# Earlier loading of the first down-projection weight slices after each fast FFN group, with the closing splits on ScalarE and VectorE rearranged

A Trainium2 kernel in raw Bass, reviewed for correctness before it was run.

## The reference

~~~python
import jax, jax.numpy as jnp
from jax import lax
import numpy as np
D_MODEL = 1024
BATCH = 1
SEQ = 512
DEPTH = 1
DEC_BATCH = 8
DEC_SEQ = 4
PAST_LEN = 4096
PAGE_SIZE = 128
MIX_WIDTH = D_MODEL
GROUP_W = MIX_WIDTH // 4
D_FF = 2816
NORM_EPS = 1e-6
A_CONV = 3
A_COLS = 3 * GROUP_W
B_CONV = 31
B_LN_EPS = 1e-5
B_COLS = 2 * GROUP_W
C_HEAD = 64
C_HEADS = GROUP_W // C_HEAD
C_DECAY_LORA = 32
C_A_LORA = 32
C_V_LORA = 16
C_G_LORA = 64
C_GN_EPS = 64e-5
C_COLS = 3 * GROUP_W + C_DECAY_LORA + C_A_LORA + C_G_LORA
POOL_WINDOWS = (2, 4, 8, 16)
POOL_GROUPS = len(POOL_WINDOWS)
POOL_GW = GROUP_W // POOL_GROUPS
POOL_BUF = max(POOL_WINDOWS) - 1
D_COLS = GROUP_W
IN_COLS = A_COLS + B_COLS + C_COLS + D_COLS
kernel_name = 'hymba_style_conv_rwkv7_pool_macaron_decoder_step'
def rmsnorm(x, g):
    xf = x.astype(jnp.float32)
    y = xf * lax.rsqrt(jnp.mean(xf * xf, axis=-1, keepdims=True) + NORM_EPS)
    return (y * g.astype(jnp.float32)).astype(x.dtype)
def layernorm(x, g, b, eps):
    xf = x.astype(jnp.float32)
    mu = jnp.mean(xf, axis=-1, keepdims=True)
    var = jnp.mean(jnp.square(xf - mu), axis=-1, keepdims=True)
    return ((xf - mu) * lax.rsqrt(var + eps) * g + b).astype(x.dtype)
def swiglu(x, w_gate, w_up, w_down):
    return (jax.nn.silu(x @ w_gate) * (x @ w_up)) @ w_down
def causal_dwconv(u, buf, w):
    K, C = w.shape
    z = jnp.concatenate([buf.astype(u.dtype), u], axis=1)
    y = lax.conv_general_dilated(z, w[:, None, :].astype(u.dtype), window_strides=(1,),
                                 padding='VALID', dimension_numbers=('NWC', 'WIO', 'NWC'),
                                 feature_group_count=C)
    return y, z[:, -(K - 1):]
def wkv7_scan(S0, r, w, k, v, kk, a):
    def step(S, inp):
        r_t, w_t, k_t, v_t, kk_t, a_t = inp
        sa = jnp.einsum('bhij,bhj->bhi', S, -kk_t)
        S = (S * w_t[:, :, None, :] + sa[..., None] * (kk_t * a_t)[:, :, None, :]
             + v_t[..., None] * k_t[:, :, None, :])
        return S, jnp.einsum('bhij,bhj->bhi', S, r_t)
    xs = tuple(jnp.moveaxis(t, 1, 0) for t in (r, w, k, v, kk, a))
    S, ys = lax.scan(step, S0, xs)
    return jnp.moveaxis(ys, 0, 1), S
def rwkv7_mixer(pc, shift, S0, W, l, v_first):
    f32 = jnp.float32
    B, T, _ = pc.shape
    prev = jnp.concatenate([shift[:, None, :].astype(pc.dtype), pc[:, :-1]], axis=1)
    xm = pc + (prev - pc) * W['c_mu'][l]
    new_shift = pc[:, -1]
    o1 = GROUP_W; o2 = 2 * GROUP_W; o3 = 3 * GROUP_W
    o4 = o3 + C_DECAY_LORA; o5 = o4 + C_A_LORA
    r, k, v, wl, al, gl = jnp.split(xm, [o1, o2, o3, o4, o5], axis=-1)
    w_log = -jax.nn.softplus(-(W['c_w0'][l] + jnp.tanh(wl) @ W['c_w2'][l]).astype(f32)) - 0.5
    decay = jnp.exp(-jnp.exp(w_log))
    a = jax.nn.sigmoid((W['c_a0'][l] + al @ W['c_a2'][l]).astype(f32))
    g = jax.nn.sigmoid(gl) @ W['c_g2'][l]
    if l == 0:
        v_first = v
    else:
        vg = jax.nn.sigmoid(W['c_v0'][l - 1] + (v @ W['c_v1'][l - 1]) @ W['c_v2'][l - 1])
        v = v + (v_first - v) * vg
    heads = lambda t: t.astype(f32).reshape(B, T, C_HEADS, C_HEAD)
    kk = heads(k * W['c_k_k'][l])
    kk = kk * lax.rsqrt(jnp.maximum(jnp.sum(kk * kk, axis=-1, keepdims=True), 1e-24))
    k = k.astype(f32) * (1.0 + (a - 1.0) * W['c_k_a'][l].astype(f32))
    rh, kh, vh, ah, wh = heads(r), heads(k), heads(v), heads(a), heads(decay)
    y, S = wkv7_scan(S0.astype(f32), rh, wh, kh, vh, kk, ah)
    mu = jnp.mean(y, axis=-1, keepdims=True)
    var = jnp.mean(jnp.square(y - mu), axis=-1, keepdims=True)
    yn = ((y - mu) * lax.rsqrt(var + C_GN_EPS)).reshape(B, T, GROUP_W)
    yn = yn * W['c_ln_g'][l].astype(f32) + W['c_ln_b'][l].astype(f32)
    bonus = jnp.sum(rh * kh * W['c_r_k'][l].astype(f32), axis=-1, keepdims=True) * vh
    out = (yn + bonus.reshape(B, T, GROUP_W)) * g.astype(f32)
    return out.astype(pc.dtype), new_shift, S.astype(S0.dtype), v_first
def pool_mixer(u, buf, d_w, d_scale, past_len):
    f32 = jnp.float32
    B, T, C = u.shape
    z = jnp.concatenate([buf.astype(u.dtype), u], axis=1)
    zf = z.astype(f32)
    cs = jnp.concatenate([jnp.zeros((B, 1, C), f32), jnp.cumsum(zf, axis=1)], axis=1)
    pos = past_len + jnp.arange(T, dtype=jnp.int32)
    outs = []
    for gi, win in enumerate(POOL_WINDOWS):
        c0, c1 = gi * POOL_GW, (gi + 1) * POOL_GW
        s = (cs[:, POOL_BUF + 1:POOL_BUF + 1 + T, c0:c1]
             - cs[:, POOL_BUF + 1 - win:POOL_BUF + 1 - win + T, c0:c1])
        cnt = jnp.minimum(pos + 1, win).astype(f32)
        outs.append(s / cnt[None, :, None] - zf[:, POOL_BUF:, c0:c1])
    diff = jnp.stack(outs, axis=2)
    y = jnp.einsum('btgc,gcd->btgd', diff, d_w.astype(f32)).reshape(B, T, C) * d_scale.astype(f32)
    return y.astype(u.dtype), z[:, -POOL_BUF:]
def token_mixing(h, st, W, l, v_first, past_len):
    conv_a, conv_b, shift_c, wkv_c, pool_d = st
    proj = h @ W['w_in'][l]
    pa, pb, pc, pd = jnp.split(proj, [A_COLS, A_COLS + B_COLS, A_COLS + B_COLS + C_COLS], axis=-1)
    a_h, a_b, a_c = jnp.split(pa, 3, axis=-1)
    a_conv, new_conv_a = causal_dwconv(a_c * a_h, conv_a, W['a_conv_w'][l])
    y_a = a_b * a_conv
    b_val, b_gate = jnp.split(pb, 2, axis=-1)
    b_conv, new_conv_b = causal_dwconv(b_val * jax.nn.sigmoid(b_gate), conv_b, W['b_conv_w'][l])
    y_b = jax.nn.silu(layernorm(b_conv + W['b_conv_b'][l], W['b_ln_g'][l], W['b_ln_b'][l], B_LN_EPS))
    y_c, new_shift_c, new_wkv_c, v_first = rwkv7_mixer(pc, shift_c, wkv_c, W, l, v_first)
    y_d, new_pool_d = pool_mixer(pd, pool_d, W['d_w'][l], W['d_scale'][l], past_len)
    y = jnp.concatenate([y_a, y_b, y_c, y_d], axis=-1) @ W['w_out'][l]
    return y, (new_conv_a, new_conv_b, new_shift_c, new_wkv_c, new_pool_d), v_first
def run_trunk(x, states, W, past_len):
    v_first = None
    new = [[], [], [], [], []]
    for l in range(DEPTH):
        f1 = swiglu(rmsnorm(x, W['ffn1_pre_g'][l]), W['ffn1_w_gate'][l], W['ffn1_w_up'][l], W['ffn1_w_down'][l])
        x = x + 0.5 * rmsnorm(f1, W['ffn1_post_g'][l])
        st = tuple(s[l] for s in states)
        y, nst, v_first = token_mixing(rmsnorm(x, W['mix_pre_g'][l]), st, W, l, v_first, past_len)
        x = x + rmsnorm(y, W['mix_post_g'][l])
        f2 = swiglu(rmsnorm(x, W['ffn2_pre_g'][l]), W['ffn2_w_gate'][l], W['ffn2_w_up'][l], W['ffn2_w_down'][l])
        x = x + 0.5 * rmsnorm(f2, W['ffn2_post_g'][l])
        for lst, s in zip(new, nst):
            lst.append(s)
    return x, [jnp.stack(s) for s in new]
def setup_inputs(seed: int = 0) -> dict:
    key = jax.random.key(seed)
    ks = iter(jax.random.split(key, 64))
    f32 = jnp.float32
    def nrm(shape, scale):
        return scale * jax.random.normal(next(ks), shape, f32)
    def gain(shape):
        return 1.0 + 0.05 * jax.random.normal(next(ks), shape, f32)
    def unif(shape, lo, hi):
        return jax.random.uniform(next(ks), shape, f32, lo, hi)
    D, F, G = D_MODEL, D_FF, GROUP_W
    return {
        'x_prompt': nrm((BATCH, SEQ, D), 1.0),
        'x_sample': nrm((DEC_BATCH, DEC_SEQ, D), 1.0),
        'state_conv_a': nrm((DEPTH, DEC_BATCH, A_CONV - 1, G), 1.0),
        'state_conv_b': nrm((DEPTH, DEC_BATCH, B_CONV - 1, G), 0.5),
        'state_shift_c': nrm((DEPTH, DEC_BATCH, C_COLS), 1.0),
        'state_wkv_c': nrm((DEPTH, DEC_BATCH, C_HEADS, C_HEAD, C_HEAD), 0.3),
        'state_pool_d': nrm((DEPTH, DEC_BATCH, POOL_BUF, G), 1.0),
        'ffn1_pre_g': gain((DEPTH, D)),
        'ffn1_post_g': gain((DEPTH, D)),
        'ffn1_w_gate': nrm((DEPTH, D, F), D ** -0.5),
        'ffn1_w_up': nrm((DEPTH, D, F), D ** -0.5),
        'ffn1_w_down': nrm((DEPTH, F, D), F ** -0.5),
        'mix_pre_g': gain((DEPTH, D)),
        'mix_post_g': gain((DEPTH, D)),
        'w_in': nrm((DEPTH, D, IN_COLS), D ** -0.5),
        'w_out': nrm((DEPTH, MIX_WIDTH, D), MIX_WIDTH ** -0.5),
        'a_conv_w': nrm((DEPTH, A_CONV, G), A_CONV ** -0.5),
        'b_conv_w': nrm((DEPTH, B_CONV, G), B_CONV ** -0.5),
        'b_conv_b': nrm((DEPTH, G), 0.02),
        'b_ln_g': gain((DEPTH, G)),
        'b_ln_b': nrm((DEPTH, G), 0.02),
        'c_mu': unif((DEPTH, C_COLS), 0.0, 1.0),
        'c_w0': unif((DEPTH, G), -6.0, 0.0),
        'c_w2': nrm((DEPTH, C_DECAY_LORA, G), 0.1),
        'c_a0': nrm((DEPTH, G), 0.1),
        'c_a2': nrm((DEPTH, C_A_LORA, G), 0.1),
        'c_g2': nrm((DEPTH, C_G_LORA, G), C_G_LORA ** -0.5),
        'c_v0': nrm((DEPTH - 1, G), 0.1),
        'c_v1': nrm((DEPTH - 1, G, C_V_LORA), G ** -0.5),
        'c_v2': nrm((DEPTH - 1, C_V_LORA, G), 0.1),
        'c_k_k': 0.85 + nrm((DEPTH, G), 0.05),
        'c_k_a': 1.0 + nrm((DEPTH, G), 0.05),
        'c_r_k': nrm((DEPTH, C_HEADS, C_HEAD), 0.1),
        'c_ln_g': gain((DEPTH, G)),
        'c_ln_b': nrm((DEPTH, G), 0.02),
        'd_w': nrm((DEPTH, POOL_GROUPS, POOL_GW, POOL_GW), POOL_GW ** -0.5),
        'd_scale': 1.0 + nrm((DEPTH, G), 0.1),
        'ffn2_pre_g': gain((DEPTH, D)),
        'ffn2_post_g': gain((DEPTH, D)),
        'ffn2_w_gate': nrm((DEPTH, D, F), D ** -0.5),
        'ffn2_w_up': nrm((DEPTH, D, F), D ** -0.5),
        'ffn2_w_down': nrm((DEPTH, F, D), F ** -0.5),
    }
def reference(x_prompt, x_sample, state_conv_a, state_conv_b, state_shift_c, state_wkv_c, state_pool_d,
              ffn1_pre_g, ffn1_post_g, ffn1_w_gate, ffn1_w_up, ffn1_w_down,
              mix_pre_g, mix_post_g, w_in, w_out, a_conv_w, b_conv_w, b_conv_b, b_ln_g, b_ln_b,
              c_mu, c_w0, c_w2, c_a0, c_a2, c_g2, c_v0, c_v1, c_v2, c_k_k, c_k_a, c_r_k, c_ln_g, c_ln_b,
              d_w, d_scale, ffn2_pre_g, ffn2_post_g, ffn2_w_gate, ffn2_w_up, ffn2_w_down):
    W = dict(ffn1_pre_g=ffn1_pre_g, ffn1_post_g=ffn1_post_g, ffn1_w_gate=ffn1_w_gate,
             ffn1_w_up=ffn1_w_up, ffn1_w_down=ffn1_w_down, mix_pre_g=mix_pre_g, mix_post_g=mix_post_g,
             w_in=w_in, w_out=w_out, a_conv_w=a_conv_w, b_conv_w=b_conv_w, b_conv_b=b_conv_b,
             b_ln_g=b_ln_g, b_ln_b=b_ln_b, c_mu=c_mu, c_w0=c_w0, c_w2=c_w2, c_a0=c_a0, c_a2=c_a2,
             c_g2=c_g2, c_v0=c_v0, c_v1=c_v1, c_v2=c_v2, c_k_k=c_k_k, c_k_a=c_k_a, c_r_k=c_r_k,
             c_ln_g=c_ln_g, c_ln_b=c_ln_b, d_w=d_w, d_scale=d_scale, ffn2_pre_g=ffn2_pre_g,
             ffn2_post_g=ffn2_post_g, ffn2_w_gate=ffn2_w_gate, ffn2_w_up=ffn2_w_up, ffn2_w_down=ffn2_w_down)
    Bp = x_prompt.shape[0]
    dt = x_prompt.dtype
    p_states = (jnp.zeros((DEPTH, Bp, A_CONV - 1, GROUP_W), dt),
                jnp.zeros((DEPTH, Bp, B_CONV - 1, GROUP_W), dt),
                jnp.zeros((DEPTH, Bp, C_COLS), dt),
                jnp.zeros((DEPTH, Bp, C_HEADS, C_HEAD, C_HEAD), state_wkv_c.dtype),
                jnp.zeros((DEPTH, Bp, POOL_BUF, GROUP_W), dt))
    y_prompt, p_new = run_trunk(x_prompt, p_states, W, 0)
    s_states = (state_conv_a, state_conv_b, state_shift_c, state_wkv_c, state_pool_d)
    y_sample, s_new = run_trunk(x_sample, s_states, W, PAST_LEN)
    new_conv_a_p, new_conv_b_p, new_shift_c_p, new_wkv_c_p, new_pool_d_p = p_new
    new_conv_a_s, new_conv_b_s, new_shift_c_s, new_wkv_c_s, new_pool_d_s = s_new
    return (y_prompt, y_sample,
            new_conv_a_p, new_conv_b_p, new_shift_c_p, new_wkv_c_p, new_pool_d_p,
            new_conv_a_s, new_conv_b_s, new_shift_c_s, new_wkv_c_s, new_pool_d_s)
_drawn_inputs = setup_inputs
def setup_inputs(seed=0):
    import zlib
    import numpy as np
    out = dict(_drawn_inputs(seed))
    spreads = {}
    factors = {'b_conv_b': 4.788,
     'b_ln_g': 3.538,
     'b_ln_b': 21.526,
     'c_ln_g': 5.127,
     'c_ln_b': 27.356,
     'ffn2_post_g': 3.645,
     'd_scale': 2.769}
    for name, (base, spread) in spreads.items():
        noise = np.random.default_rng([zlib.crc32(name.encode()), seed]).standard_normal(out[name].shape)
        drawn = base * np.exp(spread * noise) if base else spread * noise
        out[name] = __import__('jax').numpy.asarray(drawn.astype(out[name].dtype))
    for name, factor in factors.items():
        out[name] = (out[name] * factor).astype(out[name].dtype)
    return out
~~~

## The kernel before

This version passed the check below.

Parts that the change does not touch are left out, as marked.

~~~python
import numpy as np
from contextlib import ExitStack
import concourse.bass as bass
from concourse import mybir
F32 = mybir.dt.float32
F32R = mybir.dt.float32r
ALU = mybir.AluOpType
ACT = mybir.ActivationFunctionType
MUL, ADD, SUB = ALU.mult, ALU.add, ALU.subtract
P = 128
D = 1024
KD = D // P
NP_, NB, NT = 512, 8, 4
NS = NB * NT
N = NP_ + NS
H = N // 2
HP = NP_ - H
F = 2816
FT = F // P
GROUPS = ((0, 6), (6, 8), (14, 8))
G = 256
C = 64
NC_ = NP_ // C
LEVELS = (1, 2, 4, 8, 16, 32)
CD = float(np.exp(-0.5))
POOLW = (2, 4, 8, 16)
CONVB = 31
LORA, K0, K1, R0, R1, V0, V1, DD0, DD1, BV0, BV1, BG0, BG1, AC0, AC1, AH0, AH1, AB0, AB1 = range(19)
IN_TILES = (16, 12, 13, 10, 11, 14, 15, 17, 18, 6, 7, 8, 9, 4, 5, 0, 1, 2, 3)
NIN = len(IN_TILES)
C_TILE = (6, 2, 3, 0, 1, 4, 5)
PCOL = {}
# ... lines 33 to 38 left out
NPAR = _n
CCOL = {}
# ... lines 41 to 45 left out
NCON = _n
LORAW = 256
SCOL = {}
# ... lines 49 to 52 left out
NSTA = _n
# ... lines 54 to 81 left out
def program(nc, a, o):
    with ExitStack() as ctx:
        sems = {}
        def S(name):
            if name not in sems:
                sems[name] = ctx.enter_context(nc.semaphore(name))
            return sems[name]
        def sb(name, shape, dt=F32):
            return ctx.enter_context(nc.sbuf_tensor(name, [P] + shape, dt))
        x = sb("x", [KD, N])
        XH = nc.sbuf_base + 31 & ~31
        xh, xl = sb("xh", [KD, N], F32R), sb("xl", [KD, N], F32R)
        RAW, SPL = 2, 4
        raw = sb("raw", [RAW, KD, P])
        WH = nc.sbuf_base + 31 & ~31
# ... lines 97 to 105 left out
        ARENA = nc.sbuf_base + 31 & ~31
        END = nc.sbuf_usable_end
# ... lines 108 to 119 left out
        TB = spots["ffn"]
# ... lines 121 to 124 left out
        seven = at("ffn", "seven", [2, 4, 4, H], F32R, offset=TB)
        raw2 = at("ffn", "raw2", [2, KD, P], offset=TB + 32 * 4 * H)
        qb = at("ffn", "qb", [2, N], offset=TB + 32 * 4 * H)
        qq = at("ffn", "qq", [4, H], offset=TB + 32 * 4 * H + 8 * N)
# ... lines 129 to 152 left out
        UB = spots["mix"]
        ub = at("mix", "ub", [2, 514 + 6 * NB])
        DW = 527 + 19 * NB
# ... lines 156 to 180 left out
        assert spots["wkv"] >= spots["mix"]
        s0t = at("wkv", "s0t", [2, NB, C])
        zb = at("wkv", "zb", [2, 542 + 34 * NB])
        spots["xh"], spots["xl"] = XH + 2 * 4 * N, XH + (KD + 2) * 4 * N
        qnak = at("xh", "qnak", [2, 2, 2, 2, NS])
        qnrb, qakr = qnak[:, :, :, 0], qnak[:, :, :, 1]
        qbkv = at("xh", "qbkv", [2, 2, P])
        qrhs = at("xh", "qrhs", [2, P])
        qtt = at("xh", "qtt", [2, 2, 2, NS])
        qex0 = at("xh", "qex0", [NB * C])
        assert spots["xh"] <= XH + 6 * 4 * N
        qnlv = at("xl", "qnlv", [2, 2, 2, NS])
        qxx = at("xl", "qxx", [2, 2, NS])
        qtu = at("xl", "qtu", [2, P])
        qs0 = at("xl", "qs0", [2, 2, NS])
        qex1 = at("xl", "qex1", [NB * C])
        qex2 = at("xl", "qex2", [NB * C])
        assert spots["xl"] <= XH + (KD + 6) * 4 * N
        ex = (qex0, qex1, qex2, tmp2[:, 0, 0:NB * C])
        ps = ctx.enter_context(nc.psum_tensor("ps", [P, 8, 512], F32))
        def pair(n):
            return ps[:, 2 * n:2 * n + 2, 0:H]
        def C_(name, n=P, k=0, rows=P):
            return con[0:rows, CCOL[name] + k:CCOL[name] + k + n]
        def par_(name, k):
            return par[:, PCOL[name] + k:PCOL[name] + k + 1]
        ident, ones, hb = C_("ident"), C_("ones"), C_("hb")
        hsel = hb.rearrange("p (h c) -> p h c", h=2)[:, :, 0]
        def halves(t):
            return t.rearrange("p (a b) -> p a b", a=2)
        block = ctx.enter_context(nc.Block())
        FFN_UNITS = 2 * GROUPS[0][1] + KD * len(GROUPS)
        MIX0 = FFN_UNITS
        FFN2 = MIX0 + NIN + KD + 1
        assert FFN_UNITS % 4 == 0 and FFN2 % 4 == 0
        SKIP = MIX0 + NIN
        def load(sp, u0, i, s, src, k):
            sp.wait_ge(S("w_lo"), i * 4 + (u0 + s + 1))
            sp.dma_start(raw[:, s % RAW, 0:k, :].rearrange("p k n -> p (k n)"), src).then_inc(S(f"w_full{s % RAW}"), 16)
        def split_hi(act, u0, i, s, k, skip=0):
            loads = (u0 + s) // RAW + 1 - (SKIP % RAW == s % RAW and u0 + s > SKIP)
            act.wait_ge(S(f"w_full{s % RAW}"), i * 32 + 16 * loads)
            act.wait_ge(S("unit_done"), i * 4 + (u0 + s + 1))
            act.activation(wh[:, s % 4, 0:k, :], raw[:, s % RAW, 0:k, :], ACT.Copy
                           ).then_inc(S("w_hi"), 1 + skip)
        def split_lo(dve, u0, i, s, k, skip=0):
            dve.wait_ge(S("w_hi"), i * 4 + (u0 + s + 1))
            dve.tensor_tensor(wl[:, s % 4, 0:k, :], raw[:, s % RAW, 0:k, :], wh[:, s % 4, 0:k, :].bitcast(F32), SUB
                              ).then_inc(S("w_lo"), 1 + skip)
        def split_ready(pe, u0, i, s):
            pe.wait_ge(S("w_lo"), i * 4 + (u0 + s + 1 + RAW))
        def unit_done(eng, u0, i, s):
            eng.wait_ge(S("unit_done"), i * 4 + (u0 + s + 1 + SPL))
        def product(pe, out, s, order, right_h, right_l, before=None, opens=True, closes=True, parts=(0, 1)):
            for j in order:
                if before:
                    before(j)
                for left, right in ((wh, right_h), (wh, right_l), (wl, right_h)):
                    first, final = left is wh and right is right_h, left is wl
                    for n in parts:
                        last = pe.matmul(out[:, n], left[:, s, j], right[:, j, n * H:n * H + H], start=first and opens and j == order[0],
                                         stop=final and closes and j == order[-1])
            return last
        def tok(t):
            return slice(128 * t, 128 * t + 128) if t < 4 else slice(N - 128, N)
        def window(t):
            n, j = divmod(t, 3)
            return slice(n * H + (0, P, H - P)[j], n * H + (0, P, H - P)[j] + P)
        def sums_pe(pe):
            pe.wait_ge(S("n_ssq"), 1)
            for t in range(6):
                m = pe.matmul(ps[:, 6, t:t + 1], a3[:, 0, window(t)], ones[:, 0:1], start=True, stop=True)
            m.then_inc(S("n_sum"), 1)
        def spread_root_pe(pe):
            pe.wait_ge(S("n_rec"), 1)
            for t in range(6):
                k, j = divmod(t, 3)
                wide = P if j < 2 else H - 2 * P
                last = pe.matmul(ps[:, 6 + k, P * j:P * j + wide], st[:, 2, t:t + 1].to_broadcast([P, P]),
                                 ident[:, P - wide:P], start=True, stop=True)
            last.then_inc(S("n_spread"), 1)
        def root_act(act):
            act.wait_ge(S("n_first"), 1)
            act.activation(st[:, 1, 0:6], st2[:, 0, 0:6], ACT.Sqrt, scale=1.0 / D, bias=C_("eps", 1)).then_inc(S("n_root"), 1)
        def rb_act(act):
            act.wait_ge(S("n_spread"), 1)
            act.activation(halves(rb[:]), pair(3), ACT.Copy).then_inc(S("n_rb"), 1)
        def stats_dve(dve):
            dve.wait_ge(S("n_sum"), 1)
# ... lines 270 to 285 left out
        def half_spread_pe(pe, n, h, second):
            pe.wait_ge(S("n_rec"), mark(n, h, second) + 1)
            src = st2[:, 3] if second else st[:, 2]
            for j in range(3):
                wide = P if j < 2 else H - 2 * P
                last = pe.matmul(ps[:, 4 + 2 * second + h, P * j:P * j + wide],
                                 src[:, 3 * h + j:3 * h + j + 1].to_broadcast([P, P]), ident[:, P - wide:P], start=True, stop=True)
            last.then_inc(S("n_spread"), 1)
        def half_root_act(act, n, h, second):
# ... lines 295 to 301 left out
        def half_rb_act(act, n, h, second):
            act.wait_ge(S("n_spread"), mark(n, h, second) + 1)
            act.activation((rb if second else rbp)[:, part_of(h)], ps[:, 4 + 2 * second + h, 0:H], ACT.Copy,
                           scale=0.5 if n == 1 and not second else 1.0).then_inc(S("n_rb"), 1)
        def half_rec_dve(dve, n, h, second):
# ... lines 307 to 324 left out
        def added(n):
            return 6 + 3 * (n // 2) if n else 0
        def squares_act(act, n, k, src, gain=None):
            if k:
                act.wait_ge(S("n_add"), added(n) + max(k - 2, 0))
            to = sq3[:, k % 2] if k else a3
            last = act.activation(to[:, 0], src, ACT.Square)
            if gain is not None:
                last = act.activation(to[:, 2], src, ACT.Square, scale=gain)
            last.then_inc(S("n_sq"), 1)
        def squares_dve(dve, n, k):
# ... lines 336 to 343 left out
        def cross_dve(dve, n, k):
            to = sq3[:, k % 2] if k else a3
            dve.scalar_tensor_tensor(to[:, 1], f[:, k], par_(f"g{n}", k), x[:, k], MUL, MUL).then_inc(S("n_x"), 1)
        def place_of(n, h, d):
            return 8 * (n // 2) + 4 * h + d - 4
# ... lines 349 to 381 left out
        def first_act(act):
            for k in range(KD):
                act.wait_ge(S(f"in_x{k}"), 16)
                act.activation(xh[:, k], x[:, k], ACT.Copy, scale=par_("g0", k)).then_inc(S("n_xh"), 1)
        def first_dve(dve, k):
            dve.wait_ge(S("n_xh"), k + 1)
            dve.scalar_tensor_tensor(xl[:, k], x[:, k], par_("g0", k), xh[:, k].bitcast(F32), MUL, SUB).then_inc(S("n_xl"), 1)
        def row(n, h, k):
            return KD + 16 * (n // 2) + 8 * h + k
# ... lines 391 to 398 left out
        def high_act(act, n, h, k):
            c = part_of(h)
            act.wait_ge(S("h_x_new"), row(n, h, k) + 1 - KD)
            act.activation(xh[:, k, c], x[:, k, c], ACT.Copy, scale=par_(f"g{n + 1}", k)).then_inc(S("n_xh"), 1)
        def low_dve(dve, n, h, k):
            c = part_of(h)
# ... lines 405 to 407 left out
        def rows_dve(dve, n, h, first, last):
# ... lines 409 to 413 left out
            if last == KD:
                low_dve(dve, n, h, KD - 1)
        def last_units_pe(pe, n, u0, first, order, right_h, right_l, free):
            for d in range(4, KD):
                split_ready(pe, u0, 0, first + d)
# ... lines 419 to 530 left out
        BY_POOL = (0, 1, 3, 4, 6)
# ... lines 532 to 596 left out
        def fast_sp(sp, q, g, u):
            f0, nf = GROUPS[g]
            with sp.Fori(0, nf // 2) as i:
                for s in range(2):
                    sp.wait_ge(S("f_lo"), i * 10 + (5 * (16 * q + f0 - FAST0 + s) + 5))
                    if s:
                        sp.wait_ge(S("w_lo"), u + RAW)
                    else:
                        sp.wait_ge(S("q_lo"), 8 * q + 8)
                    for k in range(2):
                        src = a[f"w_gu{q}"][bass.ds(i * 4 + (2 * f0 + 2 * s + k), 1)].rearrange("a p n -> p (a n)")
                        sp.dma_start(fast_raw(s, k).rearrange("p k n -> p (k n)"), src).then_inc(S(f"f_raw{s}"), 16)
        def fast_pool(pool, q, g):
            f0, nf = GROUPS[g]
            with pool.Fori(0, nf // 2) as i:
                for s in range(2):
                    n = 16 * q + f0 - FAST0 + s
                    gate, up = fast_raw(s, 0), fast_raw(s, 1)
                    landed(pool, q, g, i, s)
                    pool.wait_ge(S("f_lo"), i * 10 + (5 * n + 7))
                    pool.tensor_tensor(sum_(0), up[:, 0:4], up[:, 4:8], ADD).then_inc(S("f_sum"), 1)
                    pool.wait_ge(S("f_sum"), i * 8 + (16 * q + 16 + 4 * n + 1))
                    pool.tensor_tensor(sum_(1), sum_(0), gate[:, 0:4], SUB).then_inc(S("f_sum"), 1)
                    pool.wait_ge(S("f_lo"), i * 10 + (5 * n + 9))
                    pool.tensor_tensor(sum_(2), gate[:, 0:4], up[:, 0:4], SUB).then_inc(S("f_sum"), 1)
                    pool.wait_ge(S("f_sum"), i * 8 + (16 * q + 16 + 4 * n + 2))
                    pool.tensor_tensor(sum_(3), gate[:, 4:8], sum_(1), SUB).then_inc(S("f_sum"), 1)
        def fast_hi(act, q, g, i, s, k, u=None):
            n = 16 * q + GROUPS[g][0] - FAST0 + s
            if k in (1, 3):
                act.wait_ge(S("f_sum"), i * 8 + (16 * q + 16 + 4 * n + k + 1))
# ... lines 628 to 630 left out
            if u is not None:
                act.wait_ge(S("unit_done"), SPL + u - 4 + (1, 2, 2, 3, 4)[k])
            act.activation(left_to(wh, k), left_of(s, k), ACT.Copy).then_inc(S("f_hi"), 1)
        def fast_lo(dve, q, g, i, s, k):
            n = 16 * q + GROUPS[g][0] - FAST0 + s
            dve.wait_ge(S("f_hi"), i * 10 + (5 * n + k + 1))
            dve.tensor_tensor(left_to(wl, k), left_of(s, k), left_to(wh, k).bitcast(F32), SUB).then_inc(S("f_lo"), 1)
        def fast_pe(pe, q, g, i, s, dn):
            f0 = GROUPS[g][0]
            n = 16 * q + f0 - FAST0 + s
            pe.wait_ge(S("h_mul"), i * 2 + (FT * q + f0 + s + 1))
            pe.wait_ge(S("d_out"), 20 * q + dn + 2 * s + 2)
# ... lines 643 to 646 left out
            for m, (high, low) in enumerate(rights):
                pe.wait_ge(S("f_lo"), i * 10 + (10 + 5 * n + (1, 2, 2, 3, 4, 4, 5)[m]))
                if m == 0:
                    pe.wait_ge(S("q_lo"), 8 * q + 8)
                if m in (2, 4, 5, 6):
                    pe.wait_ge(S("f_copy"), i * 8 + (4 * n + {2: 1, 4: 3, 5: 2, 6: 4}[m]))
                out = fast_bank(s, (0, 1, 0, 2, 0, 1, 0)[m])
                hi, lo_ = slots(wh, m), slots(wl, m)
                for j in range(4):
                    for left, right in ((hi, high), (hi, low), (lo_, high)):
                        last = pe.matmul(out, left[:, j], right[:, j], start=m in (0, 1, 3) and j == 0 and left is hi and right is high,
                                         stop=j == 3 and left is lo_, skip_group_check=True)
                last.then_inc(S("f_done"), 1)
        def fast_copy(act, q, g, i, s, k):
            f0 = GROUPS[g][0]
            n = 16 * q + f0 - FAST0 + s
            act.wait_ge(S("f_done"), i * 14 + (7 * (n + 1) + (1, 2, 3, 5)[k]))
            if k == 0:
                act.wait_ge(S("h_mul"), i * 2 + (FT * q + f0 + s + 1))
            if k == 3:
                act.wait_ge(S("h_lo"), i * 2 + (FT * q + f0 + s + 1))
            to = (silu[:, s % 2, 0:H], five[s % 2][:], silu[:, s % 2, H:N], h32[:, s % 2, H:N])[k]
            act.activation(to, fast_bank(s, (0, 1, 0, 0)[k]), ACT.Copy).then_inc(S("f_copy"), 1)
        def fast_first(dve, q, g, i, s):
            n = 16 * q + GROUPS[g][0] - FAST0 + s
            dve.wait_ge(S("f_done"), i * 14 + (7 * (n + 1) + 4))
            dve.wait_ge(S("f_copy"), i * 8 + (4 * n + 1))
            dve.tensor_tensor(silu[:, s % 2, 0:H], fast_bank(s, 2), silu[:, s % 2, 0:H], ADD)
        def fast_gate(dve, q, g, i, s):
            n = 16 * q + GROUPS[g][0] - FAST0 + s
            dve.wait_ge(S("f_copy"), i * 8 + (4 * n + 4))
            dve.tensor_tensor(h32[:, s % 2, H:N], h32[:, s % 2, H:N], five[s % 2][:], ADD).then_inc(S("f_part"), 1)
            dve.wait_ge(S("f_done"), i * 14 + (7 * (n + 1) + 6))
            dve.tensor_tensor(silu[:, s % 2, H:N], fast_bank(s, 1), silu[:, s % 2, H:N], ADD).then_inc(S("gate"), 1)
        def fast_hidden(dve, q, g, i, s):
            f0 = GROUPS[g][0]
            n = 16 * q + f0 - FAST0 + s
            dve.wait_ge(S("silu"), i * 2 + (FT * q + f0 + s + 1))
            dve.wait_ge(S("f_part"), i * 2 + (n + 1))
            dve.tensor_tensor(h32[:, s % 2, H:N], silu[:, s % 2, H:N], h32[:, s % 2, H:N], MUL)
            dve.wait_ge(S("f_done"), i * 14 + (7 * (n + 1) + 7))
            dve.wait_ge(S("h_lo"), i * 2 + (FT * q + f0 + s + 1))
            dve.tensor_tensor(h32[:, s % 2, 0:H], silu[:, s % 2, 0:H], fast_bank(s, 0), MUL).then_inc(S("h_mul"), 1)
        def hidden_row(w, i, s):
            j = bass.ds(i * 2 + s, 1) if not isinstance(i, int) else slice(2 * i + s, 2 * i + s + 1)
            return w[:, j].rearrange("p a n -> p (a n)")
        def fast_hidden_hi(act, q, g, i, s):
            act.wait_ge(S("h_mul"), i * 2 + (FT * q + GROUPS[g][0] + s + 1 + 2))
            act.activation(hidden_row(hh, i, s), h32[:, s % 2], ACT.Copy).then_inc(S("h_hi"), 1)
        def fast_hidden_lo(dve, q, g, i, s):
            dve.wait_ge(S("h_hi"), i * 2 + (FT * q + GROUPS[g][0] + s + 1))
            dve.tensor_tensor(hidden_row(hl, i, s), h32[:, s % 2], hidden_row(hh, i, s).bitcast(F32), SUB).then_inc(S("h_lo"), 1)
        def fast_tile_act(act, q, g, i, s):
            fast_copy(act, q, g, i, s, 0)
            if s:
                fast_hidden_hi(act, q, g, i, s - 1)
            fast_hi(act, q, g, i, s + 1, 0)
            fast_copy(act, q, g, i, s, 1)
            fast_copy(act, q, g, i, s, 2)
            fast_hi(act, q, g, i, s + 1, 1)
            fast_hi(act, q, g, i, s + 1, 2)
            fast_copy(act, q, g, i, s, 3)
            fast_hi(act, q, g, i, s + 1, 3)
            silu_act(act, q, i, GROUPS[g][0], s)
            fast_hi(act, q, g, i, s + 1, 4)
        def fast_tile_dve(dve, q, g, i, s):
            if s:
                fast_hidden_lo(dve, q, g, i, s - 1)
            fast_lo(dve, q, g, i, s + 1, 0)
            fast_lo(dve, q, g, i, s + 1, 1)
            fast_first(dve, q, g, i, s)
            fast_lo(dve, q, g, i, s + 1, 2)
            fast_gate(dve, q, g, i, s)
            fast_lo(dve, q, g, i, s + 1, 3)
            fast_hidden(dve, q, g, i, s)
            fast_lo(dve, q, g, i, s + 1, 4)
        def slots_free(act, q, g, s):
            f0, nf = GROUPS[g]
            act.wait_ge(S("f_done"), 7 * (16 * q + f0 - FAST0 + nf) + (2, 4, 6, 7)[s])
            act.wait_ge(S("h_mul"), FT * q + f0 + nf - 1 + 1)
        def fast_act(act, q, g, u):
            f0, nf = GROUPS[g]
            for k in range(5):
                fast_hi(act, q, g, 0, 0, k, u)
            fast_tile_act(act, q, g, 0, 0)
            with act.Fori(0, nf // 2 - 1) as i:
                for s in (1, 2):
                    fast_tile_act(act, q, g, i, s)
            end = (q, g, nf // 2 - 1, 1)
            fast_copy(act, *end, 0)
            fast_hidden_hi(act, q, g, nf // 2 - 1, 0)
            fast_copy(act, *end, 1)
            fast_copy(act, *end, 2)
            for d in range(4):
                slots_free(act, q, g, d)
                split_hi(act, u, 0, d, nf)
                if d == 0:
                    fast_copy(act, *end, 3)
                if d == 1:
                    silu_act(act, q, nf // 2 - 1, f0, 1)
            fast_hidden_hi(act, *end)
        def fast_dve(dve, q, g, u, n):
            f0, nf = GROUPS[g]
            for k, d in enumerate((4, 5, None, 6, 7)):
                fast_lo(dve, q, g, 0, 0, k)
                if d and (g > 1 or d > 5):
                    down_dve(dve, q, u - KD, g - 1, d, n)
            fast_tile_dve(dve, q, g, 0, 0)
            with dve.Fori(0, nf // 2 - 1) as i:
                for s in (1, 2):
                    fast_tile_dve(dve, q, g, i, s)
            end = (q, g, nf // 2 - 1, 1)
            fast_hidden_lo(dve, q, g, nf // 2 - 1, 0)
            fast_first(dve, *end)
            split_lo(dve, u, 0, 0, nf)
            fast_gate(dve, *end)
            split_lo(dve, u, 0, 1, nf)
            fast_hidden(dve, *end)
            split_lo(dve, u, 0, 2, nf)
            split_lo(dve, u, 0, 3, nf)
            fast_hidden_lo(dve, *end)
        def rows_mul_dve(dve, q, k, plain):
            if plain and k:
                dve.wait_ge(S("q_act"), 8 * q + 4 + k)
                dve.wait_ge(S("q_lo"), 8 * q + 4 + k)
            elif plain or k:
                dve.wait_ge(S("f_sum"), 80 * q + (16 if plain else 4 * k))
            elif q:
                dve.wait_ge(S("out"), 6 * 16)
                dve.wait_ge(S("n_rb"), mark(3, 1, 1) + 1)
                dve.wait_ge(S("h_x_new"), 4 * KD)
            else:
                dve.wait_ge(S("n_rb"), 1)
            dve.scalar_tensor_tensor(qb[:, 0], x[:, k], par_(f"g{4 * q}", k), rb[:], MUL, MUL)
            dve.scalar_tensor_tensor(qb[:, 1], x[:, 4 + k], par_(f"g{4 * q}", 4 + k), rb[:], MUL, MUL).then_inc(S("q_row"), 1)
        def sums_hi_act(act, q, k):
            act.wait_ge(S("f_sum"), 80 * q + 4 * k + 4)
            act.activation(seven[:, 0, :, k], qq[:], ACT.Copy).then_inc(S("q_act"), 1)
        def sums_lo_dve(dve, q, k):
            dve.wait_ge(S("q_act"), 8 * q + k + 1)
            dve.tensor_tensor(seven[:, 1, :, k], qq[:], seven[:, 0, :, k].bitcast(F32), SUB).then_inc(S("q_lo"), 1)
        def rows_hi_act(act, q, k, u):
            act.wait_ge(S("q_row"), 8 * q + 4 + k + 1)
            act.wait_ge(S("unit_done"), SPL + u)
            act.activation(xh[:, k, 0:H], qb[:, 0, 0:H], ACT.Copy)
            act.activation(xh[:, 4 + k], qb[:, 1], ACT.Copy).then_inc(S("q_act"), 1)
        def rows_lo_dve(dve, q, k):
            dve.wait_ge(S("q_act"), 8 * q + 4 + k + 1)
            dve.tensor_tensor(xl[:, k, 0:H], qb[:, 0, 0:H], xh[:, k, 0:H].bitcast(F32), SUB)
            dve.tensor_tensor(xl[:, 4 + k], qb[:, 1], xh[:, 4 + k].bitcast(F32), SUB).then_inc(S("q_lo"), 1)
        def ffn_pool(pool, q, u0):
            done = S("f_sum")
            for k in range(4):
                pool.wait_ge(S("q_row"), 8 * q + k + 1)
                if k:
                    pool.wait_ge(S("q_lo"), 8 * q + k)
                b11, b12, b21, b22 = qb[:, 0, 0:H], qb[:, 0, H:N], qb[:, 1, 0:H], qb[:, 1, H:N]
                pool.tensor_tensor(qq[:, 0], b12, b11, SUB).then_inc(done, 1)
                pool.tensor_tensor(qq[:, 2], b22, b12, SUB).then_inc(done, 1)
                pool.wait_ge(done, 80 * q + 4 * k + 1)
                pool.tensor_tensor(qq[:, 1], b22, qq[:, 0], SUB).then_inc(done, 1)
                pool.wait_ge(done, 80 * q + 4 * k + 3)
                pool.tensor_tensor(qq[:, 3], b21, qq[:, 1], SUB).then_inc(done, 1)
            pool.wait_ge(S("unit_done"), SPL + u0 + 2 * GROUPS[0][1])
            for g in (1, 2):
                fast_pool(pool, q, g)
        def ffn_sp(sp, q, u0, begun=0):
            u = u0
            for g, (f0, nf) in enumerate(GROUPS):
                if g:
                    fast_sp(sp, q, g, u)
                    sp.wait_ge(S("f_lo"), 10 + 5 * (16 * q + f0 - FAST0 + nf))
                else:
                    with sp.Fori(begun, nf // 2) as i:
                        for s in range(4):
                            load(sp, u, i, s, a[f"w_gu{q}"][bass.ds(i * 4 + (2 * f0 + s), 1)].rearrange("a p n -> p (a n)"), KD)
                    u += 2 * nf
                with sp.Fori(0, 2) as i:
                    for s in range(4):
                        load(sp, u, i, s, a[f"w_d{q}_{g}"][bass.ds(i * 4 + s, 1)].rearrange("a p n -> p (a n)"), nf)
                u += KD
        def ffn_pe(pe, q, u0, n):
            u, dn = u0, 0
            def input_ready(j):
                pe.wait_ge(S("n_xl"), j + 1)
            for s in range(0 if q else 4):
                split_ready(pe, u, 0, s)
                if s == 3:
                    pe.wait_ge(S("n_rb"), 1)
                if s == 2:
                    product(pe, pair(s), s, range(KD // 2), xh, xl, closes=False)
                    spread_root_pe(pe)
                    product(pe, pair(s), s, range(KD // 2, KD), xh, xl, opens=False).then_inc(S("unit_done"), 1)
                    continue
                product(pe, pair(s), s, range(KD), xh, xl, input_ready if s == 0 else None).then_inc(S("unit_done"), 1)
                if s == 1:
                    pe.wait_ge(S("in_con"), 48)
                    sums_pe(pe)
            for g, (f0, nf) in enumerate(GROUPS):
                if g:
                    with pe.Fori(0, nf // 2) as i:
                        for s in range(2):
                            fast_pe(pe, q, g, i, s, dn)
                else:
                    with pe.Fori(1, nf // 2) as i:
                        for s in range(4):
                            split_ready(pe, u, i, s)
                            pe.wait_ge(S("h_mul"), i * 2 + (FT * q + f0 + s // 2 + 1))
                            pe.wait_ge(S("d_out"), 20 * q + dn + s + 1)
                            product(pe, pair(s), s, range(KD), xh, xl).then_inc(S("unit_done"), 1)
                    u += 2 * nf
                def hidden_ready(j):
                    pe.wait_ge(S("h_lo"), FT * q + f0 + j + 1 + 2)
                def down_free(d):
                    pe.wait_ge(S("d_out"), 20 * q + dn + d + 1)
                if g == 2:
# ... lines 863 to 868 left out
                    last_units_pe(pe, 4 * q + 1, u, 0, range(nf), hh, hl, down_free)
                    continue
                with pe.Fori(0, 2) as i:
                    for s in range(4):
                        split_ready(pe, u, i, s)
# ... lines 874 to 878 left out
                dn += KD
        def silu_act(act, q, i, f0, s):
            act.wait_ge(S("gate"), i * 2 + (FT * q + f0 + s + 1))
            act.activation(silu[:, s % 2], silu[:, s % 2], ACT.Silu).then_inc(S("silu"), 1)
# ... lines 883 to 896 left out
        def hidden_split_dve(dve, q, i, f0, s):
            dve.wait_ge(S("h_mul"), i * 2 + (FT * q + f0 + s + 1 + 2))
            j = bass.ds(i * 2 + s, 1) if not isinstance(i, int) else slice(2 * i + s, 2 * i + s + 1)
            one = "p a n -> p (a n)"
            dve.tensor_copy(hh[:, j].rearrange(one), h32[:, s % 2]).then_inc(S("h_hi"), 1)
            dve.wait_ge(S("h_hi"), i * 2 + (FT * q + f0 + s + 1))
            dve.tensor_tensor(hl[:, j].rearrange(one), h32[:, s % 2], hh[:, j].rearrange(one).bitcast(F32), SUB
                              ).then_inc(S("h_lo"), 1)
        def down_dve(dve, q, u, g, d, n):
# ... lines 906 to 916 left out
        def down_act(act, q, g, d, n):
            if g == 2:
                act.wait_ge(S("d_out"), 20 * q + 4 + 2 * KD + d + 1)
                squares_act(act, n, d, f[:, d], par_(f"g{n}", d) if n < 5 else None)
        def ffn_act(act, q, u0, n):
            u = u0
            if q == 0:
                for k in range(KD):
                    squares_act(act, 0, k, x[:, k])
            for g, (f0, nf) in enumerate(GROUPS):
                if g:
# ... lines 928 to 930 left out
                    for s in range(4, KD):
                        split_hi(act, u, 0, s, nf)
                        if g == 2 and s > 4:
                            down_act(act, q, g, s - 5, n)
                    if g == 2:
                        down_act(act, q, g, 3, n)
                    u += KD
                    continue
                for s in range(0 if q == 0 else 4, 4):
                    if s > 1:
# ... lines 941 to 959 left out
                u += KD
        def ffn_dve(dve, q, u0, n):
            u = u0
            if q == 0:
# ... lines 964 to 1017 left out
        OUT_D, OUT_A = 5, 4
# ... lines 1019 to 1131 left out
        NSTAGE = 13
        HOPS = {2: "in0", 3: "u0", 4: "s0", 5: "in1", 6: "u1", 7: "s1", 8: "y"}
        BESIDE = {(0, 2): "q0", (0, 3): "q1", (0, 4): "q2", (0, 5): "q3", (0, 6): "q4", (0, 7): "q5", (0, 12): "q6",
                  (1, 2): "q7", (1, 4): "q8", (1, 6): "q9", (1, 7): "w2", (2, 2): "w3", (2, 3): "x0", (2, 5): "x1",
                  (2, 4): "y0", (2, 6): "y1", (3, 3): "y2", (3, 5): "y3", (3, 11): "b_mean", (3, 12): "b_var"}
        STAGES = [(0, 0), (0, 1)]
# ... lines 1138 to 1142 left out
        FILL = {(0, 1): 4}
        for t in range(4):
            FILL.update({(t, s): n for s, n in zip((3, 5, 7, 9, 11), (3, 3, 3, 2, 3) if t < 3 else (4, 3, 3, 3, 0))})
        TURNS = [[], []]
# ... lines 1147 to 1181 left out
        HC = "p (h c) -> p h c"
# ... lines 1183 to 1308 left out
        def wkv_act(act, t, s):
# ... lines 1310 to 1312 left out
            for p in range(2):
                if s == 0:
                    act.activation(bv[:, t % 2, p].rearrange("p a b -> p (a b)"), done(p)[:, 0:3 * P], ACT.Copy).then_inc(S("r0"), 1)
                if s == 2:
                    act.activation(tt_[:, t % 2, p, 0], done(p)[:, 0:P].rearrange(HC, h=2), ACT.Copy).then_inc(S("r2"), 1)
                if s in (4, 6, 8, 10):
                    act.activation(tt_[:, t % 2, p].rearrange("p k h c -> p (k h c)"), done(p)[:, 0:2 * P], ACT.Copy).then_inc(S(f"r{s}"), 1)
                if s == 12:
                    act.activation(tf[:, p], done(p)[:, P:2 * P].rearrange(HC, h=2), ACT.Copy).then_inc(S("r12"), 1)
        yc = ar[:, :, 0, :]
        def chain_act(act, t, hop):
            k = t % 2
            two = "p (a b) -> p a b"
            if hop in ("in0", "in1"):
                c = int(hop[2])
                act.wait_ge(S("c_injob"), 2 * t + c + 1)
                act.activation(rhs[rows(c)], ps[rows(c), 4 + k, 0:256].rearrange(two, a=2), ACT.Copy).then_inc(S("c_in"), 1)
            if hop in ("u0", "u1"):
                c = int(hop[1])
                act.wait_ge(S("c_ujob"), 2 * t + c + 1)
                act.activation(uv[rows(c), k, :, c], ps[rows(c), 4 + k, 256:512].rearrange(two, a=2), ACT.Copy).then_inc(S("c_u"), 1)
            if hop in ("s0", "s1"):
                ch = 2 * t + int(hop[1])
# ... lines 1336 to 1341 left out
            if hop == "y":
                act.wait_ge(S("c_yjob"), t + 1)
                act.activation(yc[:, :, P * t:P * t + P], ps[:, 7, 0:256].rearrange(two, a=2), ACT.Copy).then_inc(S("y_out"), 1)
        def wkv_pool(pool, t, do):
            for s in range(NSTAGE):
# ... lines 1347 to 1396 left out
        DT = slice(NP_, N)
        TWO = "p (h c) -> p h c"
# ... lines 1399 to 1510 left out
        def q_act(act, step):
# ... lines 1512 to 1523 left out
            for p in range(2):
# ... lines 1525 to 1528 left out
                if step == "q3":
                    wait_q(act, 3, p)
                    act.activation(qs0[:, p], bank(("q", 3), p)[:, 0:2 * NS].rearrange("p (k t) -> p k t", k=2), ACT.Copy).then_inc(S("q3"), 1)
                if step == "q5":
                    wait_q(act, 5, p)
                    act.activation(qxx[0:NS, p], bank(("q", 5), p)[0:NS, 0:2 * NS].rearrange(TWO, h=2), ACT.Copy).then_inc(S("q5"), 1)
                if step == "q7":
                    wait_q(act, 7, p)
                    act.activation(qrhs[0:NS, p], bank(("q", 7), p)[0:NS, 0:P], ACT.Copy).then_inc(S("q7"), 1)
                if step == "q8":
                    wait_q(act, 8, p)
                    act.activation(qtu[0:NS, p], bank(("q", 8), p)[0:NS, 0:P], ACT.Copy).then_inc(S("q8"), 1)
                if step == "b_mean":
                    act.wait_ge(S("b_cen"), p + 1)
                    act.activation(tmp2[:, p], yb[:, p], ACT.Square).then_inc(S("b_sq"), 1)
            if step == "b_var":
                act.wait_ge(S("b_sum"), 1)
                act.activation(st[:, 1, 0:5], bank(("b", 1), 0)[:, 0:5], ACT.Sqrt, scale=1.0 / G, bias=C_("eps", 1, 1)).then_inc(S("b_dev"), 1)
        def spread_samples(pool, n, rows, src):
            sel = con[rows, CCOL["bsel"]:CCOL["bsel"] + 8].unsqueeze(2).to_broadcast([NS, NB, C])
            return pool.tensor_tensor(ex[n][rows].rearrange("p (b c) -> p b c", c=C), src.unsqueeze(1).to_broadcast([NS, NB, C]), sel, MUL)
# ... lines 1550 to 1614 left out
        Y_ORDER = (0, 1, 6, 7, 2, 3, 4, 5)
        y32 = (ya[:, 0], ya[:, 1], yb[:, 0], yb[:, 1], mixf[:, 4], mixf[:, 5], yd[:, 0], yd[:, 1])
        def split_y_hi(act, n):
            act.activation(xh[:, Y_ORDER[n]], y32[Y_ORDER[n]], ACT.Copy).then_inc(S("y_hi"), 1)
        def split_y_lo(dve, n):
            dve.wait_ge(S("y_hi"), n + 1)
            k = Y_ORDER[n]
            dve.tensor_tensor(xl[:, k], y32[k], xh[:, k].bitcast(F32), SUB).then_inc(S("y_lo"), 1)
        def mixer_pe(pe):
            A, B = pair(2), pair(3)
# ... lines 1625 to 1730 left out
        def mixer_act(act):
            for m in range(3, NIN + 2):
# ... lines 1733 to 1740 left out
                if m == 19:
                    for p in range(2):
                        act.wait_ge(S("d_map"), p + 1)
                        act.activation(halves(yd[:, p]), pair(2 + p), ACT.Copy, scale=par_("ds", p)).then_inc(S("d_out_y"), 1)
                if m == 3:
                    act.wait_ge(S("xm"), 1)
# ... lines 1747 to 1756 left out
                if m == 7:
                    for p in range(2):
                        act.wait_ge(S("lora"), 4 + p + 1)
                        act.activation(halves(gg[:, p]), pair(2 + p), ACT.Copy).then_inc(S("lora_out"), 1)
                    for p in range(2):
                        act.wait_ge(S("kkraw"), p + 1)
# ... lines 1763 to 1804 left out
        def mixer_dve(dve):
# ... lines 1806 to 1808 left out
            TAPS = [(k, p) for k in range(CONVB) for p in range(2)]
# ... lines 1810 to 2133 left out
OUTS = {"y": (P, KD, N), "o_a": (P, 2, 2 + 2 * NB), "o_b": (P, 2, 30 + 30 * NB), "o_shift": (P, 7, 1 + NB),
# ... lines 2135 to 2148 left out
def kernel(**inputs):
# ... lines 2150 to 2153 left out
    a = {n: nc.dram_tensor("in_" + n, v.shape, F32, kind="ExternalInput").ap() for n, v in arrays.items()}
    o = {n: nc.dram_tensor("out_" + n, s, F32, kind="ExternalOutput").ap() for n, s in OUTS.items()}
# ... lines 2156 to 2159 left out
~~~

## The change

After a fast gate/up group, the first four down-projection slices should arrive before the splits need them, instead of passing one by one through the two `raw` slots. Slices 0 and 1 go into `raw2`, which is free once the second-to-last fast tile has been split. Slices 2 and 3 go into `raw` as soon as the last tile has been split. `split_hi` and `split_lo` take the source buffer as an argument, and the last hidden split moves ahead of slice 3 so that TensorE gets its hidden rows sooner.

~~~diff
--- before.py
+++ after.py
@@ -216,17 +216,17 @@
         SKIP = MIX0 + NIN
         def load(sp, u0, i, s, src, k):
             sp.wait_ge(S("w_lo"), i * 4 + (u0 + s + 1))
             sp.dma_start(raw[:, s % RAW, 0:k, :].rearrange("p k n -> p (k n)"), src).then_inc(S(f"w_full{s % RAW}"), 16)
-        def split_hi(act, u0, i, s, k, skip=0):
+        def split_hi(act, u0, i, s, k, skip=0, src=raw):
             loads = (u0 + s) // RAW + 1 - (SKIP % RAW == s % RAW and u0 + s > SKIP)
             act.wait_ge(S(f"w_full{s % RAW}"), i * 32 + 16 * loads)
             act.wait_ge(S("unit_done"), i * 4 + (u0 + s + 1))
-            act.activation(wh[:, s % 4, 0:k, :], raw[:, s % RAW, 0:k, :], ACT.Copy
+            act.activation(wh[:, s % 4, 0:k, :], src[:, s % RAW, 0:k, :], ACT.Copy
                            ).then_inc(S("w_hi"), 1 + skip)
-        def split_lo(dve, u0, i, s, k, skip=0):
+        def split_lo(dve, u0, i, s, k, skip=0, src=raw):
             dve.wait_ge(S("w_hi"), i * 4 + (u0 + s + 1))
-            dve.tensor_tensor(wl[:, s % 4, 0:k, :], raw[:, s % RAW, 0:k, :], wh[:, s % 4, 0:k, :].bitcast(F32), SUB
+            dve.tensor_tensor(wl[:, s % 4, 0:k, :], src[:, s % RAW, 0:k, :], wh[:, s % 4, 0:k, :].bitcast(F32), SUB
                               ).then_inc(S("w_lo"), 1 + skip)
         def split_ready(pe, u0, i, s):
             pe.wait_ge(S("w_lo"), i * 4 + (u0 + s + 1 + RAW))
         def unit_done(eng, u0, i, s):
@@ -719,8 +719,10 @@
             fast_gate(dve, q, g, i, s)
             fast_lo(dve, q, g, i, s + 1, 3)
             fast_hidden(dve, q, g, i, s)
             fast_lo(dve, q, g, i, s + 1, 4)
+        def down_from(s):
+            return raw2 if s < 2 else raw
         def slots_free(act, q, g, s):
             f0, nf = GROUPS[g]
             act.wait_ge(S("f_done"), 7 * (16 * q + f0 - FAST0 + nf) + (2, 4, 6, 7)[s])
             act.wait_ge(S("h_mul"), FT * q + f0 + nf - 1 + 1)
@@ -737,15 +739,16 @@
             fast_hidden_hi(act, q, g, nf // 2 - 1, 0)
             fast_copy(act, *end, 1)
             fast_copy(act, *end, 2)
             for d in range(4):
+                if d == 1:
+                    fast_copy(act, *end, 3)
+                if d == 2:
+                    silu_act(act, q, nf // 2 - 1, f0, 1)
+                if d == 3:
+                    fast_hidden_hi(act, *end)
                 slots_free(act, q, g, d)
-                split_hi(act, u, 0, d, nf)
-                if d == 0:
-                    fast_copy(act, *end, 3)
-                if d == 1:
-                    silu_act(act, q, nf // 2 - 1, f0, 1)
-            fast_hidden_hi(act, *end)
+                split_hi(act, u, 0, d, nf, src=down_from(d))
         def fast_dve(dve, q, g, u, n):
             f0, nf = GROUPS[g]
             for k, d in enumerate((4, 5, None, 6, 7)):
                 fast_lo(dve, q, g, 0, 0, k)
@@ -757,15 +760,15 @@
                     fast_tile_dve(dve, q, g, i, s)
             end = (q, g, nf // 2 - 1, 1)
             fast_hidden_lo(dve, q, g, nf // 2 - 1, 0)
             fast_first(dve, *end)
-            split_lo(dve, u, 0, 0, nf)
+            split_lo(dve, u, 0, 0, nf, src=down_from(0))
             fast_gate(dve, *end)
-            split_lo(dve, u, 0, 1, nf)
+            split_lo(dve, u, 0, 1, nf, src=down_from(1))
             fast_hidden(dve, *end)
             split_lo(dve, u, 0, 2, nf)
+            fast_hidden_lo(dve, *end)
             split_lo(dve, u, 0, 3, nf)
-            fast_hidden_lo(dve, *end)
         def rows_mul_dve(dve, q, k, plain):
             if plain and k:
                 dve.wait_ge(S("q_act"), 8 * q + 4 + k)
                 dve.wait_ge(S("q_lo"), 8 * q + 4 + k)
@@ -814,14 +817,21 @@
             u = u0
             for g, (f0, nf) in enumerate(GROUPS):
                 if g:
                     fast_sp(sp, q, g, u)
-                    sp.wait_ge(S("f_lo"), 10 + 5 * (16 * q + f0 - FAST0 + nf))
-                else:
-                    with sp.Fori(begun, nf // 2) as i:
-                        for s in range(4):
-                            load(sp, u, i, s, a[f"w_gu{q}"][bass.ds(i * 4 + (2 * f0 + s), 1)].rearrange("a p n -> p (a n)"), KD)
-                    u += 2 * nf
+                    for s in range(4):
+                        if s % 2 == 0:
+                            sp.wait_ge(S("f_lo"), 10 + 5 * (16 * q + f0 - FAST0 + nf - 1 + s // 2))
+                        to = down_from(s)[:, s % RAW, 0:nf, :].rearrange("p k n -> p (k n)")
+                        sp.dma_start(to, a[f"w_d{q}_{g}"][s]).then_inc(S(f"w_full{s % RAW}"), 16)
+                    for s in range(4, KD):
+                        load(sp, u, 0, s, a[f"w_d{q}_{g}"][s], nf)
+                    u += KD
+                    continue
+                with sp.Fori(begun, nf // 2) as i:
+                    for s in range(4):
+                        load(sp, u, i, s, a[f"w_gu{q}"][bass.ds(i * 4 + (2 * f0 + s), 1)].rearrange("a p n -> p (a n)"), KD)
+                u += 2 * nf
                 with sp.Fori(0, 2) as i:
                     for s in range(4):
                         load(sp, u, i, s, a[f"w_d{q}_{g}"][bass.ds(i * 4 + s, 1)].rearrange("a p n -> p (a n)"), nf)
                 u += KD
~~~

## The check

The check is the build for the chip, then a run in the instruction-level simulator with its race detector on. The run must end, and the outputs must be finite and agree with the reference within bounds. The ways it can end:

A. it passes
B. a data race: two accesses to the same memory (SBUF, PSUM or DRAM) that nothing orders, a PSUM bank conflict among them
C. a semaphore race: a wait that different increments can meet, or an increment or clear that is not ordered with a wait and can change what the wait sees
D. deadlock or hang: instructions wait on each other for ever, whether the build finds the cycle, the simulator stops, or the run times out
E. NaN or inf turns up in an output or on the way
F. wrong values: finite, but they differ from the reference by more than the check allows
G. a read of memory that was never written or still holds another tile's data, or an access out of bounds
H. the build refuses the kernel: no space, an operand or instruction that the hardware rules do not allow, or a check of the builder such as low-precision accumulation
I. the chip stops the program with an error

## The review, before the run

**`raw2` being free.** From the waits in `fast_sp`, even fast tiles use `raw2` and odd ones use `raw`. `f_lo` starts at 10 and gains 5 per tile. For q=0, g=1 (taking FAST0 as 6), slices 0 and 1 wait for `f_lo` >= 45. That means seven tiles are split, including tile 6, the last one in `raw2`. Split k=3 needs all four of that tile's `f_sum` increments, so the Pool reads are over too. Slices 2 and 3 wait for 50, so tile 7 has left `raw`. Safe.

**`raw2` used again.** Group 2's first `fast_sp` DMA into `raw2` waits only on `f_lo` and `q_lo`. SP has by then passed `load(sp, u, 0, s, ...)` for s=4..7. The first of these needs `w_lo` >= u+5, which means slices 0 to 2 are split. Safe. `qb` and `qq` share these bytes, but they are finished at `q_lo` >= 8q+8. Later mixer users of this arena could not all be inspected.

**`raw` slots.** Slice 4 overwrites slice 2 and slice 5 overwrites slice 3. The waits u+5 and u+6 cover those splits.

**Deadlock.** ScalarE runs split 0, copy 3, split 1, silu, split 2, hidden high, split 3. VectorE runs split 0, gate, split 1, hidden, split 2, hidden low, split 3. Each wait points at work already placed earlier on the other engine. The early DMAs need only `f_lo`. No cycle found.

**Shapes and sources.** `a[f"w_d{q}_{g}"][s]` is [P, nf·P] and matches the flattened destination. The default `src=raw` is right for slices 2 to 7, and slices 0 and 1 use `raw2` in both splits. Arithmetic is unchanged.

**Completion semaphores: the place that deserves the least trust.** The destinations of slices 0 and 2 are now separate, but both DMAs still end in `.then_inc(S(f"w_full{s % RAW}"), 16)`. Slices 0 and 2 share `w_full0`, and slices 1 and 3 share `w_full1`.

In the old code slice 2 went through `load`, which waits for `w_lo` >= u+3. So slice 0 had been split, and therefore had landed, before slice 2 was issued. At most one DMA per semaphore was in flight.

That wait is gone for s=2 and s=3. Only `f_lo` stands between the two issues. The last tile's `f_lo` increments depend on `f_raw1`, Pool sums and `fast_hi`. None of them depends on `w_full0`, because ScalarE first waits on it in `split_hi(act, u, 0, 0, ...)`, after all of those `fast_hi` calls. Nothing orders slice 0's completion before slice 2's issue.

Numbers for q=0, g=1: u=20, and ten even units have left `w_full0` at 160. Slice 0's split waits for 20//2+1 = 11 loads, or 176. Slice 2's split waits for 192. With both DMAs outstanding, 176 can be met by some engines' increments from slice 0 and the rest from slice 2, or by slice 2 alone. ScalarE would then read `raw2[:, 0]` before it is full. The Trainium skill's DMA page describes this case: two in-flight DMAs on one semaphore can satisfy the first one's threshold early, so each in-flight slot needs its own semaphore. Issue from the same SP queue does not order completions.

The same happens at `w_full1`, and again in group 2 and in the second FFN. In simulated time slice 0 may well land first, so values could come out right. A detector that works on ordering should still object to the ambiguous wait. `f_raw{s}` also takes two DMAs, but both halves belong to one tile. Separate semaphores for the `raw2` slices would restore the rule.

Chances: A 18%, B 8%, C 66%, D 3%, E 1%, F 1%, G 1%, H 1%, I 1%.

Forecast: C

## The result

The version failed with a semaphore race.

~~~text
SemaphoreRace: Activation (I-7659) waits for semaphore $101 w_full0 >= 176, which can be met by SP (I-262) (incremented it to 176) and also by SP (I-265) (incremented it to 192): on hardware the wait may pass after either.
~~~

## The repair

A later version passed the same check. Against the failing version:

~~~diff
--- before.py
+++ after.py
@@ -738,19 +738,18 @@
             fast_copy(act, *end, 0)
             fast_hidden_hi(act, q, g, nf // 2 - 1, 0)
             fast_copy(act, *end, 1)
             fast_copy(act, *end, 2)
             for d in range(4):
                 if d == 1:
                     fast_copy(act, *end, 3)
                 if d == 2:
                     silu_act(act, q, nf // 2 - 1, f0, 1)
-                if d == 3:
                     fast_hidden_hi(act, *end)
                 slots_free(act, q, g, d)
                 split_hi(act, u, 0, d, nf, src=down_from(d))
         def fast_dve(dve, q, g, u, n):
             f0, nf = GROUPS[g]
             for k, d in enumerate((4, 5, None, 6, 7)):
                 fast_lo(dve, q, g, 0, 0, k)
                 if d and (g > 1 or d > 5):
                     down_dve(dve, q, u - KD, g - 1, d, n)
@@ -759,20 +758,20 @@
                 for s in (1, 2):
                     fast_tile_dve(dve, q, g, i, s)
             end = (q, g, nf // 2 - 1, 1)
             fast_hidden_lo(dve, q, g, nf // 2 - 1, 0)
             fast_first(dve, *end)
             split_lo(dve, u, 0, 0, nf, src=down_from(0))
             fast_gate(dve, *end)
             split_lo(dve, u, 0, 1, nf, src=down_from(1))
             fast_hidden(dve, *end)
+            fast_hidden_lo(dve, *end)
             split_lo(dve, u, 0, 2, nf)
-            fast_hidden_lo(dve, *end)
             split_lo(dve, u, 0, 3, nf)
         def rows_mul_dve(dve, q, k, plain):
             if plain and k:
                 dve.wait_ge(S("q_act"), 8 * q + 4 + k)
                 dve.wait_ge(S("q_lo"), 8 * q + 4 + k)
             elif plain or k:
                 dve.wait_ge(S("f_sum"), 80 * q + (16 if plain else 4 * k))
             elif q:
                 dve.wait_ge(S("out"), 6 * 16)
@@ -812,24 +811,24 @@
                 pool.tensor_tensor(qq[:, 3], b21, qq[:, 1], SUB).then_inc(done, 1)
             pool.wait_ge(S("unit_done"), SPL + u0 + 2 * GROUPS[0][1])
             for g in (1, 2):
                 fast_pool(pool, q, g)
         def ffn_sp(sp, q, u0, begun=0):
             u = u0
             for g, (f0, nf) in enumerate(GROUPS):
                 if g:
                     fast_sp(sp, q, g, u)
-                    for s in range(4):
-                        if s % 2 == 0:
-                            sp.wait_ge(S("f_lo"), 10 + 5 * (16 * q + f0 - FAST0 + nf - 1 + s // 2))
-                        to = down_from(s)[:, s % RAW, 0:nf, :].rearrange("p k n -> p (k n)")
-                        sp.dma_start(to, a[f"w_d{q}_{g}"][s]).then_inc(S(f"w_full{s % RAW}"), 16)
-                    for s in range(4, KD):
+                    sp.wait_ge(S("f_lo"), 10 + 5 * (16 * q + f0 - FAST0 + nf - 1))
+                    for s in range(2):
+                        to = raw2[:, s, 0:nf, :].rearrange("p k n -> p (k n)")
+                        sp.dma_start(to, a[f"w_d{q}_{g}"][s]).then_inc(S(f"w_full{s}"), 16)
+                    sp.wait_ge(S("f_lo"), 10 + 5 * (16 * q + f0 - FAST0 + nf))
+                    for s in range(2, KD):
                         load(sp, u, 0, s, a[f"w_d{q}_{g}"][s], nf)
                     u += KD
                     continue
                 with sp.Fori(begun, nf // 2) as i:
                     for s in range(4):
                         load(sp, u, i, s, a[f"w_gu{q}"][bass.ds(i * 4 + (2 * f0 + s), 1)].rearrange("a p n -> p (a n)"), KD)
                 u += 2 * nf
                 with sp.Fori(0, 2) as i:
                     for s in range(4):
~~~

## Which parts matter

Each of these was run through the same check:

- only the part of the repair at lines 747 to 747 (from `if d == 3:`) of the failing version: failed with a semaphore race, as before
- only the part of the repair at lines 768 to 769 (from `split_lo(dve, u, 0, 2, nf)`) of the failing version: failed with a semaphore race, as before
- only the part of the repair at lines 821 to 826 (from `for s in range(4):`) of the failing version: passed the check

## Why

**The fault.** Slices 0 and 2 of a down projection count on one semaphore, and slices 1 and 3 on another: `.then_inc(S(f"w_full{s % RAW}"), 16)` with `RAW` = 2. The change gave slices 0 and 1 their own destination in `raw2`. It also stopped the first four slices from going through `load`.

`load` begins with `sp.wait_ge(S("w_lo"), i * 4 + (u0 + s + 1))`. For slice 2 that is `w_lo` >= u+3, which is reached when slice 0's low split is done. The low split waits for the high split, and the high split waits for slice 0 on `w_full0`. The old wait thus protected the `raw` slot and also ensured that slice 0 had been waited for before slice 2 was issued. The new loop keeps only the `f_lo` wait.

**The order of events.** The tool's numbers match the first FFN, group 1:
- u = 12 + 8 = 20, so ten even units have brought `w_full0` to 160.
- Slice 0 takes it to 176 and slice 2 to 192.
- `split_hi` for slice 0 waits for 16 * (20 // 2 + 1) = 176. `SKIP` is 36 + 19 = 55, so it subtracts nothing.

SP issues slices 0 and 1 once all but the last fast tile are split. It issues slices 2 and 3 once the last one is split as well.

On ScalarE every `fast_hi` of the group stands before the group's `split_hi` of slice 0 in program order. The `f_lo` value that releases slice 2 can therefore be reached while ScalarE has not yet waited on `w_full0` for slice 0. Both DMAs may then be in flight. The wait for 176 can be met by the first (I-262, to 176) or by the second (I-265, to 192), and that is the message. The gap of three also fits the loop: slice 0, slice 1, the second `f_lo` wait, slice 2.

**What the repair does.** The part at lines 821 to 826 passed alone, so it is the cure. Compared line by line, most of it repeats the failing code:
- the two `f_lo` thresholds are the same;
- `raw2[:, s, ...]` is what `down_from(s)[:, s % RAW, ...]` gave for slices 0 and 1;
- slices 2 and 3 keep their source, `raw` slot and semaphore.

What is new is that `for s in range(2, KD):` sends slices 2 and 3 through `load`. They now wait for `w_lo` >= u+3 and u+4. Slice 2 is issued only after slice 0's wait has passed and its split is done, and slice 3 likewise after slice 1. This is real ordering, and it does not merely quieten the check. Slices 0 and 1 may still fly together, since they use different semaphores.

**What has nothing to do with it.** Moving `fast_hidden_hi` (line 747) and moving `fast_hidden_lo` (lines 768 to 769) each failed with a semaphore race as before. The passing run of the third part kept the failing version's order of both.

**What is not settled.** Only one report is printed. By the same code `w_full1`, group 2 and the second FFN should be ambiguous too, but no run shows a separate report for them. Separate semaphores for the `raw2` slices would be another way to make the waits unambiguous (not run). No run shows whether the values would have been right.

## On a chip

Yes, it could do harm. The Trainium skill's page "DMA: Bandwidth & Descriptors" says that a DMA's engines finish independently, and that two DMAs in flight on one semaphore can fill the first one's threshold before it has fully landed, which was observed on trn2. ScalarE could then split `raw2[:, 0]` while parts of it still hold older bytes, giving wrong weights without an error; this kernel was not run on a chip.

## The review in hindsight

The forecast was right, and the report bears out its numbers: a threshold of 176 on `w_full0`, with the second DMA taking it to 192.

The deciding step was to ask what the removed `load` call had been ordering besides the `raw` slot. The review found that `w_lo` >= u+3 implied slice 0 had landed. It then checked whether the remaining `f_lo` wait implied the same, and showed that it does not, because every `fast_hi` of the group precedes that group's `split_hi` of slice 0 on ScalarE. Having argued from the printed waits that the new buffers are free, it still examined the completion semaphores separately.

The remedy it suggested was separate semaphores. The repair that passed restores the `w_lo` wait for slices 2 and 3 instead. The review had described that wait but did not offer it as a fix.

## What to carry to other kernels

When a load gains its own buffer and a slot-reuse wait is dropped, check what else that wait ordered; here it also kept one DMA at a time on each `w_full` semaphore. For every pair of consecutive DMAs on one semaphore that are waited for separately, find the chain from a wait for the first one (the consumer's or the issuing engine's own) to the second one's issue. Separate destinations and a common issuing queue do not provide it. If the chain is missing, order the second issue after the first wait, which passed here, or follow the skill page's rule of one semaphore per in-flight slot.
